# A change to a kernel

A Trainium2 kernel in raw Bass. Each change is traced through the code before it is run; then its result is given, and at the end why.

## The inputs

From the reference program:

~~~python
D_MODEL = 1024
BATCH = 1
SEQ = 1024
DEPTH = 1
DEC_BATCH = 1
DEC_SEQ = 1024
PAST_LEN = 128
HEAD_DIM = 64
HEADS_PER_GROUP = 4
ATTN_PATTERNS = ((128, 1), (512, 4), (2048, 16))
N_ATTN_HEADS = HEADS_PER_GROUP * len(ATTN_PATTERNS)
ATTN_WIDTH = N_ATTN_HEADS * HEAD_DIM
ATTN_OUT_WIDTH = HEADS_PER_GROUP * HEAD_DIM
ROPE_DIM = HEAD_DIM // 4
ROPE_THETA = 500000.0
POOL_WINDOWS = (2, 4, 8, 16)
POOL_WIDTH = D_MODEL // 2
POOL_GROUP = POOL_WIDTH // len(POOL_WINDOWS)
IN_WIDTH = POOL_WIDTH + 3 * ATTN_WIDTH
D_FF = -(-8 * D_MODEL // (3 * 256)) * 256
BLOCK_Q = 64
NORM_EPS = 1e-6
kernel_name = "gated_pool_dilated_attn_encoder"
_drawn_inputs = setup_inputs
def setup_inputs(seed: int = 0) -> dict:
    key = jax.random.key(seed)
    ks = jax.random.split(key, 18)
    f32 = jnp.float32
    def dense(k, shape, fan_in):
        return jax.random.normal(k, shape, f32) * (fan_in ** -0.5)
    def gain(k, shape):
        return 1.0 + 0.05 * jax.random.normal(k, shape, f32)
    return {
        "x_prompt": jax.random.normal(ks[0], (BATCH, SEQ, D_MODEL), f32),
        "x_sample": jax.random.normal(ks[1], (DEC_BATCH, DEC_SEQ, D_MODEL), f32),
        "norm_mix": gain(ks[2], (DEPTH, D_MODEL)),
        "w_in": dense(ks[3], (DEPTH, D_MODEL, IN_WIDTH), D_MODEL),
        "pool_maps": dense(ks[4], (DEPTH, len(POOL_WINDOWS), POOL_GROUP, POOL_GROUP), POOL_GROUP),
        "pool_scale": gain(ks[5], (DEPTH, POOL_WIDTH)),
        "w_up_pool": dense(ks[6], (DEPTH, POOL_WIDTH, D_MODEL), POOL_WIDTH),
        "w_up_attn": dense(ks[7], (DEPTH, ATTN_OUT_WIDTH, D_MODEL), ATTN_OUT_WIDTH),
        "w_gate": dense(ks[8], (DEPTH, D_MODEL, 2 * D_MODEL), D_MODEL),
        "b_gate": 0.02 * jax.random.normal(ks[9], (DEPTH, 2 * D_MODEL), f32),
        "w_out": dense(ks[10], (DEPTH, D_MODEL, D_MODEL), D_MODEL),
        "norm_ffn": gain(ks[11], (DEPTH, D_MODEL)),
        "w_ffn_gate": dense(ks[12], (DEPTH, D_MODEL, D_FF), D_MODEL),
        "w_ffn_up": dense(ks[13], (DEPTH, D_MODEL, D_FF), D_MODEL),
        "w_ffn_down": dense(ks[14], (DEPTH, D_FF, D_MODEL), D_FF),
        "norm_final": gain(ks[15], (D_MODEL,)),
    }
def setup_inputs(seed=0):
    import zlib
    import numpy as np
    out = dict(_drawn_inputs(seed))
    spreads = {}
    factors = {'b_gate': 8.0}
    for name, (base, spread) in spreads.items():
        noise = np.random.default_rng([zlib.crc32(name.encode()), seed]).standard_normal(out[name].shape)
        drawn = base * np.exp(spread * noise) if base else spread * noise
        out[name] = __import__('jax').numpy.asarray(drawn.astype(out[name].dtype))
    for name, factor in factors.items():
        out[name] = (out[name] * factor).astype(out[name].dtype)
    return out
~~~

## The kernel

This version passes the check below. Parts that the changes do not touch are left out, as marked.

~~~python
from contextlib import ExitStack
import numpy as np
import concourse.bass as bass
from concourse import mybir
F32 = mybir.dt.float32
F32R = mybir.dt.float32r
ALU = mybir.AluOpType
ACT = mybir.ActivationFunctionType
AX_X = mybir.AxisListType.X
P = 128
SEQS, T, D = 2, 1024, 1024
KD = D // P
TT = T // P
H2 = 512
HEAD, HPG, GROUPS = 64, 4, 3
# ... lines 16 to 19 left out
POOL_GROUPS = 4
# ... lines 21 to 24 left out
REC = 2 * HEAD + 4
UNITS = 2 * TT
BIG = 3.0e38
CREDIT = {"bank_full": 3, "w_ready": 1, "p_ready": 1, "y_sum": 1, "y_ready": 2, "x_added": 8,
          "out_stored0": 16, "out_stored1": 16}
N_V = (11, 8, 8)
PER_SEQ = {
# ... lines 32 to 44 stand in the diff
def due(name, s, n):
    step = 16 if name in DMA_SEMS else 1
    return s * (PER_SEQ[name] * step) + (CREDIT.get(name, 0) + n * step)
# ... lines 48 to 51 left out
def window(g, b):
# ... lines 53 to 58 left out
    if g == 1:
        r = b // 2
        return 256 * r, 256, (2 * r, 2 * r + 1), 1 + b % 2
# ... lines 62 to 68 stand in the diff
    for n in range(len(tiles) // 4):
        steps += tiles[4 * n:4 * n + 4] + values[3 * n:3 * n + 3]
# ... lines 71 to 85 stand in the diff
        self.job, self.before = {}, {}
        self.reader = [("x_added", b + 1 - 8) for b in range(8)]
# ... lines 88 to 106 stand in the diff
        self.fills = [n + GATE_STEPS * GATE_FILLS for n in self.fills]
        self.reader = [("x_added", 16 * GATE_STEPS + b + 1 - 8) for b in range(8)]
        self.norm(2)
        self.ffn0 = list(self.fills)
        self.total = [n + FFN_STEPS * FFN_FILLS for n in self.fills]
    def norm(self, which):
        for t in range(TT):
# ... lines 114 to 119 stand in the diff
            self.take(("proj", g, j), bank, "rope_read", 8 * g + j + 1)
        else:
            self.take(("proj", g, j), bank, "v_ready", sum(N_V[:g]) + j - 8 + 1)
    def take(self, name, bank, sem, count):
        self.fills[bank] += 1
        self.job[name] = (bank, self.fills[bank])
        self.before[name] = self.reader[bank]
        self.reader[bank] = (sem, count)
GATE_STEPS, GATE_FILLS = 4, 4
FFN_STEPS, FFN_FILLS = FF_TILES // 2, 3
PLAN = Plan()
CHUNKS = []
for _g in range(GROUPS):
# ... lines 133 to 146 stand in the diff
        return j % 2, j // 2
    return j // 2, j % 2
class Chain:
    def __init__(self, eng, sem):
        self.eng, self.sem, self.base, self.n = eng, sem, 0, 0
    def link(self, ins):
        self.n += 1
        ins.then_inc(self.sem, 1)
        self.eng.wait_ge(self.sem, self.base + self.n)
# ... lines 156 to 162 left out
def encoder(nc, x, w_in, maps, w_up_pool, w_up_attn, w_gate, w_out, w_fg, w_fu, w_fd,
# ... lines 164 to 166 left out
    with ctx:
# ... lines 168 to 170 left out
        def at(name, offset, shape, dt=F32):
            return nc.alloc_sbuf_tensor_at(name, [P] + shape, dt, offset=base + offset)
        h_hi, h_lo = at("h_hi", 0, [KD, T], F32R), at("h_lo", 32768, [KD, T], F32R)
        SLOT = 65536
        w_hi = [at(f"w_hi{s}", SLOT + 8192 * s, [D], F32R) for s in range(4)]
        w_lo = [at(f"w_lo{s}", SLOT + 8192 * s + 4096, [D], F32R) for s in range(4)]
        raw = [at(f"raw{r}", SLOT + 32768 + 4096 * r, [D]) for r in range(2)]
# ... lines 178 to 194 stand in the diff
        r_sh, r_c, r_s = (at(f"rope_t{i}", MR + 27648 + 2048 * i, [H2]) for i in range(3))
        o_st = at("o_st", MR + 33792, [4, REC])
        pw0, pw1, pooled = (at("pw0", MR + 35904, [1040]), at("pw1", MR + 40064, [1040]),
                            at("pooled", MR + 44224, [T]))
        mix_hi, mix_lo = at("mix_hi", MR, [4, T], F32R), at("mix_lo", MR + 16384, [4, T], F32R)
# ... lines 200 to 203 left out
        SR = MR + 49152
        act_t = at("act_t", SR, [3, H2])
        off = [SR + 6144]
        def small(name, shape):
            n = int(np.prod(shape)) * 4
            o = off[0]
            off[0] = o + (n + 31) // 32 * 32
            return at(name, o, shape)
        ident_sb = small("ident_sb", [P])
        g_mix, g_ffn = small("g_mix", [KD]), small("g_ffn", [KD])
# ... lines 214 to 221 stand in the diff
        raw_in = [sem(f"raw_in{r}") for r in range(2)]
        w_ready = [sem(f"w_ready{s}") for s in range(4)]
        w_hi_done, zeroed, eps_set, const_in, dve_chain = (
# ... lines 225 to 236 stand in the diff
            return s * PLAN.total[b] + (CREDIT["bank_full"] + n)
        def split_by(s, slot, n):
            return s * (F_TOTAL if slot < 2 else D_TOTAL) + (CREDIT["w_ready"] + n)
# ... lines 240 to 316 left out
        def _(pool):
            chain = Chain(pool, w_hi_done)
# ... lines 319 to 322 left out
            def split(s, r, n_raw, slot, width=D):
# ... lines 324 to 326 left out
                nc.gpsimd.tensor_tensor(w_lo[slot][:, 0:width], raw[r][:, 0:width],
                                        w_hi[slot][:, 0:width].bitcast(F32), ALU.subtract
                                        ).then_inc(w_ready[slot], 1)
            SPLITS = len(CHUNKS) + 8 * GATE_STEPS + 6 * FFN_STEPS
            with pool.Fori(0, SEQS) as s:
                saved = chain.enter(s, SPLITS)
                last_use = {}
                for c, (slot, what, job) in enumerate(CHUNKS):
                    if slot in last_use:
                        b, n = PLAN.job[last_use[slot]]
                        pool.wait_ge(bank_full[b], filled(s, b, n))
                    else:
                        b, n = ((5, -2), (7, -2), (0, 0), (7, 0))[slot]
# ... lines 340 to 355 stand in the diff
                    gate_use(3, 1)
                    split(s, 0, r0 + 3, 0)
                    gate_use(5, 1)
                    split(s, 1, r0 + 3, 1, 6 * P)
                    gate_use(7, 1)
                    split(s, 0, r0 + 4, 0)
                    gate_use(3, 2)
                    split(s, 1, r0 + 4, 1)
                    gate_use(0, 0)
                    split(s, 0, r0 + 5, 2)
                    gate_use(7, 0)
                    split(s, 1, r0 + 5, 3)
                    chain.leave(inner, GATE_STEPS, 8)
                with pool.Fori(0, FFN_STEPS) as i:
                    inner = chain.enter(i, 6)
                    def ffn_use(b, n):
                        pool.wait_ge(bank_full[b], filled(s, b, PLAN.ffn0[b] + i * FFN_FILLS + n))
# ... lines 373 to 388 left out
        def _(pe):
            for b in range(8):
                pe.sem_inc(bank_full[b], CREDIT["bank_full"])
            pe.wait_ge(const_in, 16 * 6)
            def col_job(bank, slot, half, ks, first, last, rhs=(h_hi, h_lo), w0=0):
                o = ps[:, bank, :]
                for k in ks:
# ... lines 396 to 400 left out
                    ins = nc.tensor.matmul(o, wl, rh, start=False, stop=(k == last))
# ... lines 402 to 406 left out
            def v_job(bank, g, v, ks):
                o = ps[:, bank, 0:256]
                first = v_tokens(g)[v]
                for k in ks:
                    slot, kk = 2 + k // 4, k % 4
# ... lines 412 to 416 left out
                    ins = nc.tensor.matmul(o, ll, rh, start=False, stop=(k == KD - 1))
                if ks[-1] == KD - 1:
                    ins.then_inc(bank_full[bank], 1)
            def proj_steps(s, job, ks):
                j, bank = job[-1], PLAN.job[job][0]
                if ks[0] == 0:
# ... lines 423 to 445 stand in the diff
                    for half in range(2):
                        b = PLAN.job[f"n{which}", t, half][0]
                        reader, n = PLAN.before[f"n{which}", t, half]
                        pe.wait_ge(sems[reader], due(reader, s, n))
                        for k in range(4):
                            c = (4 * half + k) * P
                            ins = nc.tensor.transpose(ps[:, b, k * P:(k + 1) * P], xn[:, t % 2, c:c + P],
                                                      ident_sb[:, :])
                        ins.then_inc(bank_full[b], 1)
            def scores(s, unit):
                g, u = unit // UNITS, unit % UNITS
                pair, b = u // TT, u % TT
                lo, wid, _, _ = window(g, b)
                if u == 0:
                    pe.wait_ge(qk_ready, due("qk_ready", s, 8 * (g + 1)))
                for h in range(2):
                    bank = PLAN.job["s", unit, h][0]
                    reader, n = PLAN.before["s", unit, h]
# ... lines 464 to 501 left out
            def row_step(s, n_w, n_y, n_x, reader):
                for rnd in range(2):
                    for j in range(2):
# ... lines 505 to 507 left out
                        for b in range(8):
# ... lines 509 to 514 left out
                            tok, col = slice(t * P, (t + 1) * P), slice(n * H2, (n + 1) * H2)
                            nc.tensor.matmul(o, y_hi[j][:, tok], w_hi[2 + j][:, col], start=(j == 0), stop=False)
                            nc.tensor.matmul(o, y_hi[j][:, tok], w_lo[2 + j][:, col], start=False, stop=False)
                            ins = nc.tensor.matmul(o, y_lo[j][:, tok], w_hi[2 + j][:, col],
                                                   start=False, stop=(j == 1))
                            if j == 1:
                                ins.then_inc(bank_full[b], 1)
            with pe.Fori(0, SEQS) as s:
                norm_transposes(s, 1, range(5))
                for n, t in enumerate((5, 6, 7)):
                    proj_steps(s, ("proj", 0, n // 2), range(4 * (n % 2), 4 * (n % 2) + 4))
                    norm_transposes(s, 1, [t])
                proj_steps(s, ("proj", 0, 1), range(4, 8))
                for j in range(2, 8 + N_V[0]):
                    proj_steps(s, ("proj", 0, j), range(KD))
                for unit in range(GROUPS * UNITS + 1):
# ... lines 531 to 574 stand in the diff
                        counts = [(1, 1, 2), (2, 3, 3)][j]
                        f = i * 2 + (j - 1)
                        def bank_read(b, name, n):
                            if j == 0:
                                pe.wait_ge(x_added, due("x_added", s, i * 16 + (b + 1 - 8)))
                            else:
                                pe.wait_ge(sems[name], due(name, s, n))
                        for c in range(3):
                            pe.wait_ge(w_ready[slots[c]], split_by(s, slots[c], i * F_GATE + (F_PROJ + counts[c])))
# ... lines 584 to 595 left out
                    last = i * 2 + 1
                    reader = ([(name, last * 2 + (half + 1)) for name in ("a_read", "b_read") for half in range(2)]
# ... lines 598 to 615 left out
        def _(act):
            act.sem_inc(p_ready, CREDIT["p_ready"])
# ... lines 618 to 640 left out
            def exp_unit(s, unit):
# ... lines 642 to 644 left out
                for h in range(2):
                    ins = nc.scalar.activation(prob[:, u % 2, h, 0:wid], masked[:, h, 0:wid], ACT.Exp,
                                               bias=o_st[:, u % 4, 2 * HEAD + h:2 * HEAD + h + 1],
                                               scale=HEAD ** -0.5,
                                               accum_out=o_st[:, u % 4, 2 * HEAD + 2 + h:2 * HEAD + 3 + h])
                ins.then_inc(p_ready, 1)
            def evict_probs(s, unit):
                wid = window(unit // UNITS, unit % TT)[1]
                b, n = PLAN.job["pt", unit]
                act.wait_ge(bank_full[b], filled(s, b, n))
                nc.scalar.copy(probT[:, 0:2 * wid // P, :],
                               ps[:, b, 0:2 * wid].rearrange("p (n q) -> p n q", q=P)
                               ).then_inc(pt_ready, 1)
            def evict_unit(s, unit):
                g, u = unit // UNITS, unit % UNITS
                b, n = PLAN.job["o", unit]
                act.wait_ge(bank_full[b], filled(s, b, n))
                nc.scalar.copy(o_st[:, u % 4, 0:2 * HEAD], ps[:, b, 0:2 * HEAD]).then_inc(o_ready, 1)
                act.wait_ge(o_ready, due("o_ready", s, unit + 1))
                pair, qb = u // TT, u % TT
                by_res = scratch[2 * g + pair].rearrange("(i r) c -> r i c", r=DIL[g])
                n = T // DIL[g] // P
# ... lines 667 to 674 stand in the diff
                for dst, src in ((rope_sb[:, :, :], rope), (masks_sb[:, :, :], masks), (diag_sb[:, :], diag)):
                    act.dma_start(dst, src).then_inc(tab_in, 16)
                for t in range(TT + 1):
# ... lines 678 to 686 left out
                for unit in range(GROUPS * UNITS + 1):
# ... lines 688 to 691 left out
                    if unit:
                        evict_unit(s, unit - 1)
                        for job in done(3 * unit - 1, 3 * unit + 1):
                            if job[0] == "u":
# ... lines 696 to 723 stand in the diff
                    for j in range(2):
                        f = i * 2 + j
                        nc.scalar.copy(b_now[:, :], b_g[:, :].rearrange("p (g f) -> p f g", g=2)[:, bass.ds(f, 1), :]
                                       .rearrange("p a g -> p (a g)")).then_inc(bias_ready, 1)
                        act.wait_ge(bias_ready, due("bias_ready", s, f + 1))
                        for half in range(2):
                            act.wait_ge(bank_full[4 + half], filled(s, 4 + half, i * GATE_FILLS + (PLAN.gate0[4 + half] + j + 1)))
                            act.wait_ge(y_ready, due("y_ready", s, f * 2 + (half - 1)))
                            nc.scalar.activation(act_t[:, half, :], ps[:, 4 + half, :], ACT.Sigmoid,
                                                 bias=b_now[:, 0:1]).then_inc(sig_ready, 1)
                        for half in range(2):
                            act.wait_ge(bank_full[6 + half], filled(s, 6 + half, i * GATE_FILLS + (PLAN.gate0[6 + half] + j + 1)))
                            act.wait_ge(y_sum, due("y_sum", s, f * 2 + half))
                            nc.scalar.activation(act_t[:, 2, :], ps[:, 6 + half, :], ACT.Sigmoid,
                                                 bias=b_now[:, 1:2]).then_inc(sig_ready, 1)
# ... lines 739 to 772 left out
        def _(dve):
            dve.sem_inc(y_sum, CREDIT["y_sum"])
# ... lines 775 to 822 left out
            def softmax_unit(s, unit):
                _, wid, _, m = window(unit // UNITS, unit % TT)
                for h in range(2):
                    b, n = PLAN.job["s", unit, h]
                    dve.wait_ge(bank_full[b], filled(s, b, n))
                n = unit
                dve.wait_ge(p_ready, due("p_ready", s, n))
                mask = diag_sb[:, 0:wid] if m == 3 else masks_sb[:, m, 0:wid]
                V_.tensor_tensor(masked[:, :, 0:wid], ps[:, 4:6, 0:wid],
                                 mask.unsqueeze(1).broadcast_to([P, 2, wid]), ALU.add
                                 ).then_inc(s_read, 1)
                dve.wait_ge(s_read, due("s_read", s, n + 1))
                chain.link(V_.reduce_max(mx[:, :], masked[:, :, 0:wid], AX_X))
                if n >= 4:
# ... lines 837 to 906 stand in the diff
                    dve.wait_ge(bank_full[b], filled(s, b, i * fills_step + (fills0[b] + first + idx // 8 + 1)))
                    xs = X[:, t, n * H2:(n + 1) * H2]
                    V_.tensor_tensor(xs, xs, ps[:, b, :], ALU.add).then_inc(x_added, 1)
            def y_low(s, j, half, n):
                dve.wait_ge(yhi_ready, due("yhi_ready", s, n))
                tok = slice(half * H2, (half + 1) * H2)
                V_.tensor_tensor(y_lo[j][:, tok], act_t[:, half, :], y_hi[j][:, tok].bitcast(F32), ALU.subtract
                                 ).then_inc(y_ready, 1)
            with dve.Fori(0, SEQS) as s:
# ... lines 916 to 919 left out
                    rope_job(s, 0, j)
                for unit in range(GROUPS * UNITS):
                    softmax_unit(s, unit)
# ... lines 923 to 938 stand in the diff
                        for half in range(2):
                            dve.wait_ge(sig_ready, due("sig_ready", s, f * 4 + (half + 1)))
                            a = act_t[:, half, :]
                            V_.tensor_tensor(a, a, ps[:, half, :], ALU.mult).then_inc(a_read, 1)
                        for half in range(2):
                            dve.wait_ge(sig_ready, due("sig_ready", s, f * 4 + (half + 3)))
                            c = act_t[:, 2, :]
                            V_.tensor_tensor(c, c, ps[:, 2 + half, :], ALU.mult).then_inc(b_read, 1)
                            dve.wait_ge(b_read, due("b_read", s, f * 2 + (half + 1)))
                            a = act_t[:, half, :]
                            V_.tensor_tensor(a, a, c, ALU.add).then_inc(y_sum, 1)
# ... lines 950 to 994 left out
    return rope, masks.astype(np.float32), diag.astype(np.float32), np.eye(P, dtype=np.float32), edge
# ... lines 996 to 1011 left out
    scratch = nc.dram_tensor("records", (2 * GROUPS, T, REC), F32, kind="Internal").ap()
# ... lines 1013 to 1017 left out
~~~

## The check

Each version is built for the chip and then run in the instruction-level simulator with its race detector on. The run must end, and the outputs must be finite and agree with the reference within bounds. A version can fail by a data race, a semaphore race, a deadlock, NaN or inf, wrong values, a read of memory that it has not written, or a refusal by the build. The simulator fills memory that was never written with NaN and refuses most reads of bytes that still belong to an earlier tile.

## Change 1, to the kernel above

~~~diff
--- before.py
+++ after.py
@@ -32,13 +32,13 @@
     "ss_ready": 24, "std_ready": 24, "xn_ready": 16, "htmp_ready": 32, "hhi_ready": 32, "h_ready": 32,
     "rope_read": 24, "qk_ready": 24, "v_ready": sum(N_V), "s_read": 48, "negmax_ready": 48, "p_ready": 48,
     "pt_ready": 48, "o_ready": 48, "u_ready": 8, "pooled_ready": 4, "pool_hi_ready": 4, "pool_ready": 4,
-    "mixed_ready": 8, "diff_ready": 8, "weight_ready": 8, "mtok_ready": 8, "mhi_ready": 4, "mT_ready": 4,
+    "mix_read": 8, "mix_hi_ready": 4, "mixed_ready": 4, "diff_ready": 2, "weight_ready": 2, "merged": 2, "mhi_ready": 4, "mT_ready": 4,
     "a_read": 16, "b_read": 16, "sig_ready": 76, "y_sum": 60, "yhi_ready": 60, "y_ready": 60,
     "x_added": 240, "fin_ready": 8, "bias_ready": 8,
 }
 DMA_SEMS = {"tab_in": 3, "gfin_in": 1}
 DMA_SEMS.update({f"x_in{t}": 2 for t in range(TT)})
-DMA_SEMS.update({f"rec_in{t}": 2 for t in range(4)})
+DMA_SEMS.update({"rec_in0": 4, "rec_in1": 4})
 DMA_SEMS.update({f"o_stored{n}": 12 for n in range(4)})
 DMA_SEMS.update({"out_stored0": 4, "out_stored1": 4})
 PER_SEQ.update(DMA_SEMS)
@@ -62,7 +62,7 @@
     return P * b, P, (b,), 3
 def phase_steps(g):
     if g == GROUPS - 1:
-        return [(("u", j), k) for j in range(8) for k in range(KD)]
+        return [(("u", j), k) for j in reversed(range(8)) for k in range(KD)]
     tiles = [(("proj", g + 1, j), k) for j in range(8) for k in range(KD)]
     values = [(("proj", g + 1, 8 + v), k) for v in range(N_V[g + 1]) for k in range(KD)]
     steps, tiles = tiles[:2 * KD], tiles[2 * KD:]
@@ -71,15 +71,25 @@
     return steps + values[len(tiles) // 4 * 3:]
 def cut(g):
     steps = phase_steps(g)
+    n_parts = 3 * UNITS if g < GROUPS - 1 else 3 * (UNITS - 2)
     cost = [1 if job[0] == "proj" and job[2] >= 8 else 2 for job, _ in steps]
     total, parts, at_time = sum(cost), [[] for _ in range(3 * UNITS)], 0
     for step, c in zip(steps, cost):
-        parts[at_time * 3 * UNITS // total].append(step)
+        parts[at_time * n_parts // total].append(step)
         at_time += c
     return parts
-PARTS = [p for g in range(3) for p in cut(g)]
+PARTS = [p for g in range(GROUPS) for p in cut(g)] + [[], [], []]
 def done(first, last):
     return [job for p in PARTS[max(first, 0):last + 1] for job, k in p if k == KD - 1]
+LAST = (GROUPS - 1) * UNITS
+POOL_DVE = {LAST + 4: [("add", 3, 0, 1)], LAST + 5: [("add", 3, 2, 3)], LAST + 6: [("mean", 3)],
+            LAST + 8: [("lo", 3), ("add", 2, 0, 0)], LAST + 9: [("add", 2, 1, 2)], LAST + 10: [("mean", 2)],
+            LAST + 11: [("add", 1, 0, 0)], LAST + 12: [("lo", 2), ("add", 1, 1, 1)], LAST + 13: [("mean", 1)],
+            LAST + 15: [("lo", 1), ("add", 0, 0, 0)]}
+POOL_ACT = {LAST + 7: 3, LAST + 11: 2, LAST + 14: 1}
+for _g, _n in ((3, 9), (2, 13), (1, 16)):
+    for _h in range(2):
+        PARTS[3 * (LAST + _n) + _h].append((("mix", 2 * _g + _h), KD - 1))
 class Plan:
     def __init__(self):
         self.fills = [0] * 8
@@ -88,19 +98,23 @@
         self.norm(1)
         for j in range(8 + N_V[0]):
             self.proj(0, j)
-        for n in range(GROUPS * UNITS):
-            for h in range(2):
-                self.take(("s", n, h), 4 + h, "s_read", n + 1)
-            self.take(("pt", n), 6, "pt_ready", n + 1)
-            self.take(("o", n), 7, "o_ready", n + 1)
+        for n in range(GROUPS * UNITS + 1):
+            if n < GROUPS * UNITS:
+                for h in range(2):
+                    self.take(("s", n, h), 4 + h, "s_read", n + 1)
+            if n:
+                self.take(("pt", n - 1), 6, "pt_ready", n)
+                self.take(("o", n - 1), 7, "o_ready", n)
             for part in PARTS[3 * n:3 * n + 3]:
                 for job, k in part:
-                    if k == 0 and job[0] == "proj":
+                    if job[0] == "mix":
+                        self.mix(job[1])
+                    elif k == 0 and job[0] == "proj":
                         self.proj(job[1], job[2])
                     elif k == 0:
-                        self.take(job, job[1] % 4, "u_ready", job[1] + 1)
-        for j in range(8):
-            self.take(("mix", j), j, "mixed_ready", j + 1)
+                        self.take(job, 1 - job[1] % 2, "u_ready", 8 - job[1])
+        for j in range(2):
+            self.mix(j)
         for j in range(4):
             self.take(("mt", j), 4 + j, "mT_ready", j + 1)
         self.gate0 = list(self.fills)
@@ -114,6 +128,8 @@
             for half in range(2):
                 self.take((f"n{which}", t, half), 2 * (t % 4) + half, "htmp_ready",
                           16 * (which - 1) + 2 * t + half + 1)
+    def mix(self, j):
+        self.take(("mix", j), 2 + j % 2, "mix_read", 2 * (3 - j // 2) + j % 2 + 1)
     def proj(self, g, j):
         bank = j % 2 if j < 8 or g and j >= 14 else 2 + j % 2
         if j < 8:
@@ -133,14 +149,14 @@
     CHUNKS += [(0, ("q", _g, 0), ("proj", _g, 2 if _g == 0 else 1)), (1, ("q", _g, 1), ("proj", _g, 3)),
                (2, ("v", _g, 0), ("proj", _g, 7 + N_V[_g])), (3, ("v", _g, 1), ("proj", _g, 7 + N_V[_g])),
                (0, ("k", _g, 0), ("proj", _g, 5)), (1, ("k", _g, 1), ("proj", _g, 7))]
-CHUNKS += [(_g % 2, ("u", _g), ("u", 2 * _g + 1)) for _g in range(POOL_GROUPS)]
-CHUNKS += [(0, ("maps", 0), ("mix", 3)), (1, ("maps", 1), ("mix", 7))]
+CHUNKS += [(1 - _g % 2, ("u", _g), ("u", 2 * _g)) for _g in reversed(range(POOL_GROUPS))]
+CHUNKS += [(0, ("maps", 1), ("mix", 5)), (1, ("maps", 0), ("mix", 1))]
 F_PROJ, F_GATE, F_FFN = sum(c[0] == 0 for c in CHUNKS), 3, 2
 D_PROJ = sum(c[0] == 2 for c in CHUNKS)
 F_TOTAL = F_PROJ + F_GATE * GATE_STEPS + F_FFN * FFN_STEPS
 D_TOTAL = D_PROJ + GATE_STEPS + FFN_STEPS
 RAW_PROJ = len(CHUNKS) // 2
-DVE_STEPS = 194
+DVE_STEPS = 129
 RAW_TOTAL = RAW_PROJ + 5 * GATE_STEPS + 3 * FFN_STEPS
 def order(g, j):
     if g == 0 and j < 4:
@@ -178,17 +194,16 @@
         XR = SLOT + 40960
         X = at("X", XR, [TT, D])
         qk = [at("qk_even", XR, [4, T]), at("qk_odd", XR + 16384, [4, T])]
-        pool_hi, pool_lo = at("pool_hi", XR, [T], F32R), at("pool_lo", XR + 4096, [T], F32R)
-        mtok = at("mtok", XR + 8192, [TT, 256])
-        U = at("U", XR + 16384, [POOL_GROUPS, T])
-        rec = at("rec", XR + 16384, [4, 6, REC])
+        U = at("U", XR + 16384, [POOL_GROUPS, T + 16])
         YR = XR + 32768
         y_hi = [at(f"y_hi{j}", YR + 8192 * j, [T], F32R) for j in range(2)]
         y_lo = [at(f"y_lo{j}", YR + 8192 * j + 4096, [T], F32R) for j in range(2)]
         rope_sb = at("rope_sb", YR, [2, T])
+        rec = [at("rec0", XR, [4, 6, REC]), at("rec1", YR + 512, [4, 6, REC])]
         masks_sb, diag_sb = at("masks_sb", YR + 8192, [3, 256]), at("diag_sb", YR + 11264, [P])
         MR = YR + 16384
         V = [at("V_even", MR, [11, 256]), at("V_odd", MR + 11264, [8, 256])]
+        pool_hi, pool_lo = at("pool_hi", MR + 11264, [T], F32R), at("pool_lo", MR + 15360, [T], F32R)
         masked = at("masked", MR + 19456, [2, 256])
         prob = at("prob", MR + 21504, [2, 2, 256])
         probT = at("probT", MR + 25600, [4, P])
@@ -214,8 +229,8 @@
         p_scale, b_g, edge_sb = small("p_scale", [4]), small("b_g", [16]), small("edge_sb", [4, 16])
         zero, eps, b_now = small("zero", [1]), small("eps", [1]), small("b_now", [2])
         ss, std, rstd, mx = small("ss", [2]), small("std", [2]), small("rstd", [2]), small("mx", [2])
-        mn, d3, e3, wd = small("mn", [4]), small("d3", [3, 4]), small("e3", [3, 4]), small("wd", [3, 4])
-        den, rden, coef = small("den", [4]), small("rden", [4]), small("coef", [3, 4])
+        mn, den, rden = (at(name, SR + 64 * i, [16]) for i, name in enumerate(("mn", "den", "rden")))
+        d3, e3, wd, coef = (at(name, SR + 192 * (i + 1), [3, 16]) for i, name in enumerate(("d3", "e3", "wd", "coef")))
         assert base + off[0] <= nc.sbuf_usable_end
         ps = ctx.enter_context(nc.psum_tensor("ps", [P, 8, H2], F32))
         bank_full = [sem(f"bank_full{b}") for b in range(8)]
@@ -225,12 +240,12 @@
             sem(n) for n in ("w_hi_done", "zeroed", "eps_set", "const_in", "dve_chain"))
         sems = {name: sem(name) for name in PER_SEQ}
         (ss_ready, std_ready, xn_ready, htmp_ready, hhi_ready, h_ready, rope_read, qk_ready, v_ready, s_read,
-         negmax_ready, p_ready, pt_ready, o_ready, u_ready, pooled_ready, pool_hi_ready, pool_ready, mixed_ready,
-         diff_ready, weight_ready, mtok_ready, mhi_ready, mT_ready, a_read, b_read, sig_ready, y_sum, yhi_ready,
+         negmax_ready, p_ready, pt_ready, o_ready, u_ready, pooled_ready, pool_hi_ready, pool_ready, mix_read,
+         mix_hi_ready, mixed_ready, diff_ready, weight_ready, merged, mhi_ready, mT_ready, a_read, b_read, sig_ready, y_sum, yhi_ready,
          y_ready, x_added, fin_ready, bias_ready, tab_in, gfin_in) = (
             sems[name] for name in PER_SEQ if not name[-1].isdigit())
         x_in = [sems[f"x_in{t}"] for t in range(TT)]
-        rec_in = [sems[f"rec_in{t}"] for t in range(4)]
+        rec_in = [sems[f"rec_in{t}"] for t in range(2)]
         o_stored = [sems[f"o_stored{t}"] for t in range(4)]
         out_stored = [sems[f"out_stored{t}"] for t in range(2)]
         def filled(s, b, n):
@@ -340,16 +355,20 @@
                         pool.wait_ge(bank_full[b], filled(s, b, n))
                     last_use[slot] = job
                     split(s, c % 2, c // 2 + 1, slot, 2 * P if what[0] == "maps" else D)
+                for g in range(POOL_GROUPS):
+                    pool.wait_ge(mix_hi_ready, due("mix_hi_ready", s, g + 1))
+                    nc.gpsimd.tensor_tensor(mix_lo[:, g, :], U[:, g, 8:8 + T], mix_hi[:, g, :].bitcast(F32),
+                                            ALU.subtract).then_inc(mixed_ready, 1)
                 with pool.Fori(0, GATE_STEPS) as i:
                     inner = chain.enter(i, 8)
                     def gate_use(b, n):
                         pool.wait_ge(bank_full[b], filled(s, b, PLAN.gate0[b] + i * GATE_FILLS + n))
                     r0 = RAW_PROJ + i * 5
-                    b, n = PLAN.job["mix", 3]
+                    b, n = PLAN.job["mix", 5]
                     pool.wait_ge(bank_full[b], filled(s, b, n))
                     gate_use(5, -2)
                     split(s, 0, r0 + 2, 0, 6 * P)
-                    b, n = PLAN.job["mix", 7]
+                    b, n = PLAN.job["mix", 1]
                     pool.wait_ge(bank_full[b], filled(s, b, n))
                     gate_use(7, -2)
                     split(s, 1, r0 + 1, 1)
@@ -423,23 +442,44 @@
                     reader, n = PLAN.before[job]
                     pe.wait_ge(sems[reader], due(reader, s, n))
                 if job[0] == "u":
-                    tile, half, chunks = j // 2, j % 2, 2 * GROUPS
+                    tile, half, chunks = 3 - j // 2, j % 2, 2 * GROUPS
+                    begins = half == 1
                 elif j < 8:
                     (tile, half), chunks = order(job[1], j), 2 * job[1]
+                    begins = half == 0
                 else:
                     if ks[0] == 0:
                         pe.wait_ge(w_ready[2], split_by(s, 2, job[1] + 1))
                         pe.wait_ge(w_ready[3], split_by(s, 3, job[1] + 1))
                     v_job(bank, job[1], j - 8, ks)
                     return
-                if ks[0] == 0 and half == 0:
+                if ks[0] == 0 and begins:
                     pe.wait_ge(w_ready[tile % 2], split_by(s, tile % 2, chunks + tile // 2 + 1))
                 if job in (("proj", 0, 0), ("proj", 0, 2)) and ks[0] == 0:
                     pe.wait_ge(h_ready, due("h_ready", s, 8 * (half + 1)))
                 col_job(bank, tile % 2, half, ks, 0, KD - 1)
             def projections(s, part):
                 for job, k in PARTS[part]:
-                    proj_steps(s, job, [k])
+                    if job[0] == "mix":
+                        mix_job(s, job[1])
+                    else:
+                        proj_steps(s, job, [k])
+            def mix_job(s, j):
+                g, half = j // 2, j % 2
+                b = PLAN.job["mix", j][0]
+                reader, n = PLAN.before["mix", j]
+                pe.wait_ge(sems[reader], due(reader, s, n))
+                slot = 1 - g // 2
+                if half == 0:
+                    pe.wait_ge(pool_ready, due("pool_ready", s, POOL_GROUPS - g))
+                    if g % 2:
+                        pe.wait_ge(w_ready[slot], split_by(s, slot, F_PROJ))
+                o, m = ps[:, b, :], slice((g % 2) * P, (g % 2 + 1) * P)
+                tok = slice(half * H2, (half + 1) * H2)
+                nc.tensor.matmul(o, w_hi[slot][:, m], pool_hi[:, tok], start=True, stop=False)
+                nc.tensor.matmul(o, w_hi[slot][:, m], pool_lo[:, tok], start=False, stop=False)
+                nc.tensor.matmul(o, w_lo[slot][:, m], pool_hi[:, tok], start=False, stop=True
+                                 ).then_inc(bank_full[b], 1)
             def norm_transposes(s, which, tiles):
                 for t in tiles:
                     pe.wait_ge(xn_ready, due("xn_ready", s, 8 * (which - 1) + t + 1))
@@ -531,44 +571,28 @@
                     busy = unit < GROUPS * UNITS
                     if busy:
                         scores(s, unit)
-                        projections(s, 3 * unit)
+                    projections(s, 3 * unit)
                     if unit:
                         prob_transposes(s, unit - 1)
-                    if busy:
-                        projections(s, 3 * unit + 1)
+                    projections(s, 3 * unit + 1)
                     if unit:
                         prob_v(s, unit - 1)
-                    if busy:
-                        projections(s, 3 * unit + 2)
-                for j in range(8):
-                    g, half = j // 2, j % 2
-                    b = PLAN.job["mix", j][0]
-                    reader, n = PLAN.before["mix", j]
-                    pe.wait_ge(sems[reader], due(reader, s, n))
-                    if half == 0:
-                        pe.wait_ge(pool_ready, due("pool_ready", s, g + 1))
-                        if g % 2 == 0:
-                            pe.wait_ge(w_ready[g // 2], split_by(s, g // 2, F_PROJ))
-                    o, m = ps[:, b, :], slice((g % 2) * P, (g % 2 + 1) * P)
-                    tok = slice(half * H2, (half + 1) * H2)
-                    nc.tensor.matmul(o, w_hi[g // 2][:, m], pool_hi[:, tok], start=True, stop=False)
-                    nc.tensor.matmul(o, w_hi[g // 2][:, m], pool_lo[:, tok], start=False, stop=False)
-                    nc.tensor.matmul(o, w_lo[g // 2][:, m], pool_hi[:, tok], start=False, stop=True
-                                     ).then_inc(bank_full[b], 1)
-                for t in range(TT):
-                    pe.wait_ge(mtok_ready, due("mtok_ready", s, t + 1))
+                    projections(s, 3 * unit + 2)
+                for half in range(2):
+                    mix_job(s, half)
+                for batch in range(2):
+                    pe.wait_ge(merged, due("merged", s, batch + 1))
                     for pair in range(2):
-                        job = ("mt", 2 * (t // 4) + pair)
+                        job = ("mt", 2 * batch + pair)
                         b = PLAN.job[job][0]
-                        if t % 4 == 0:
-                            reader, n = PLAN.before[job]
-                            pe.wait_ge(sems[reader], due(reader, s, n))
-                        ins = nc.tensor.transpose(ps[:, b, (t % 4) * P:(t % 4 + 1) * P],
-                                                  mtok[:, t, pair * P:(pair + 1) * P], ident_sb[:, :])
-                        if t % 4 == 3:
-                            ins.then_inc(bank_full[b], 1)
+                        reader, n = PLAN.before[job]
+                        pe.wait_ge(sems[reader], due(reader, s, n))
+                        for t in range(4):
+                            ins = nc.tensor.transpose(ps[:, b, t * P:(t + 1) * P],
+                                                      rec[batch][:, t, pair, 0:2 * HEAD], ident_sb[:, :])
+                        ins.then_inc(bank_full[b], 1)
                 with pe.Fori(0, GATE_STEPS) as i:
-                    pe.wait_ge(mixed_ready, due("mixed_ready", s, 8))
+                    pe.wait_ge(mixed_ready, due("mixed_ready", s, POOL_GROUPS))
                     pe.wait_ge(mT_ready, due("mT_ready", s, 4))
                     for j in range(2):
                         slots = [(3 * j + c) % 2 for c in range(3)]
@@ -667,8 +691,17 @@
                 act.dma_start(by_res[qb // n, (qb % n) * P:(qb % n + 1) * P, :], o_st[:, u % 4, :]
                               ).then_inc(o_stored[u % 4], 16)
             def load_rec(s, t):
-                act.dma_start(rec[:, t % 4, :, :], scratch[:, t * P:(t + 1) * P, :].rearrange("q t c -> t q c")
-                              ).then_inc(rec_in[t % 4], 16)
+                act.dma_start(rec[t // 4][:, t % 4, :, :], scratch[:, t * P:(t + 1) * P, :].rearrange("q t c -> t q c")
+                              ).then_inc(rec_in[t // 4], 16)
+            def evict_mix(s, j):
+                g, half = j // 2, j % 2
+                b, n = PLAN.job["mix", j]
+                act.wait_ge(bank_full[b], filled(s, b, n))
+                nc.scalar.activation(U[:, g, 8 + half * H2:8 + (half + 1) * H2], ps[:, b, :], ACT.Identity,
+                                     scale=p_scale[:, g:g + 1]).then_inc(mix_read, 1)
+            def round_pooled(s, g):
+                act.wait_ge(pooled_ready, due("pooled_ready", s, POOL_GROUPS - g))
+                nc.scalar.copy(pool_hi[:, :], pooled[:, :]).then_inc(pool_hi_ready, 1)
             with act.Fori(0, SEQS) as s:
                 for t in range(TT):
                     act.dma_start(X[:, t, :], x_t[s, t]).then_inc(x_in[t], 16)
@@ -696,28 +729,33 @@
                                 b, n = PLAN.job[job]
                                 j = job[1]
                                 act.wait_ge(bank_full[b], filled(s, b, n))
-                                nc.scalar.copy(U[:, j // 2, (j % 2) * H2:(j % 2 + 1) * H2], ps[:, b, :]
+                                nc.scalar.copy(U[:, j // 2, 8 + (j % 2) * H2:8 + (j % 2 + 1) * H2], ps[:, b, :]
                                                ).then_inc(u_ready, 1)
+                            elif job[0] == "mix":
+                                evict_mix(s, job[1])
                             elif job[2] >= 8:
                                 evict_v(s, job[1], job[2] - 8)
-                for g in range(POOL_GROUPS):
-                    act.wait_ge(pooled_ready, due("pooled_ready", s, g + 1))
-                    nc.scalar.copy(pool_hi[:, :], pooled[:, :]).then_inc(pool_hi_ready, 1)
+                    if unit in POOL_ACT:
+                        round_pooled(s, POOL_ACT[unit])
+                round_pooled(s, 0)
                 for n in range(4):
                     act.wait_ge(o_stored[n], due(f"o_stored{n}", s, 12))
-                for t in range(4):
+                for t in range(TT):
                     load_rec(s, t)
-                for t in range(TT):
-                    act.wait_ge(diff_ready, due("diff_ready", s, t + 1))
+                for half in range(2):
+                    evict_mix(s, half)
+                for g in range(POOL_GROUPS):
+                    act.wait_ge(mix_read, due("mix_read", s, 8))
+                    nc.scalar.copy(mix_hi[:, g, :], U[:, g, 8:8 + T]).then_inc(mix_hi_ready, 1)
+                for batch in range(2):
+                    act.wait_ge(diff_ready, due("diff_ready", s, batch + 1))
                     nc.scalar.activation(e3[:, :, :], d3[:, :, :], ACT.Exp).then_inc(weight_ready, 1)
-                    if t < 4:
-                        act.wait_ge(mtok_ready, due("mtok_ready", s, t + 1))
-                        load_rec(s, t + 4)
                 for j in range(4):
                     b, n = PLAN.job["mt", j]
                     act.wait_ge(bank_full[b], filled(s, b, n))
                     nc.scalar.copy(m_hi[:, j % 2, (j // 2) * H2:(j // 2 + 1) * H2], ps[:, b, :]
                                    ).then_inc(mhi_ready, 1)
+                act.wait_ge(mixed_ready, due("mixed_ready", s, POOL_GROUPS))
                 for t in range(TT):
                     act.dma_start(X[:, t, :], x_t[s, t]).then_inc(x_in[t], 16)
                 with act.Fori(0, GATE_STEPS) as i:
@@ -837,70 +875,59 @@
                     dve.wait_ge(o_stored[n % 4], due(f"o_stored{n % 4}", s, n // 4))
                 V_.tensor_scalar(o_st[:, n % 4, 2 * HEAD:2 * HEAD + 2], mx[:, :], -HEAD ** -0.5, None, ALU.mult
                                  ).then_inc(negmax_ready, 1)
-            def evict_mix(s, g):
-                for half in range(2):
-                    b, n = PLAN.job["mix", 2 * g + half]
-                    dve.wait_ge(bank_full[b], filled(s, b, n))
-                    tok = slice(half * H2, (half + 1) * H2)
-                    chain.link(V_.tensor_scalar(mix_hi[:, g, tok], ps[:, b, :], p_scale[:, g:g + 1], None, ALU.mult))
-                    V_.scalar_tensor_tensor(out=mix_lo[:, g, tok], in0=ps[:, b, :], scalar=p_scale[:, g:g + 1],
-                                            in1=mix_hi[:, g, tok].bitcast(F32), op0=ALU.mult, op1=ALU.subtract
-                                            ).then_inc(mixed_ready, 1)
-            def pool_windows(s, g):
-                w = 2 << g
-                dve.wait_ge(u_ready, due("u_ready", s, 2 * (g + 1)))
-                V_.memset(pw0[:, 0:8], 0.0)
-                V_.memset(pw0[:, 1032:1040], 0.0)
-                chain.link(V_.tensor_copy(pw0[:, 8:1032], U[:, g, :]))
-                cur, nxt, n = pw0, pw1, 1040
-                for k in range(g + 1):
-                    n -= 1 << k
-                    chain.link(V_.tensor_tensor(nxt[:, 0:n], cur[:, 0:n], cur[:, (1 << k):n + (1 << k)], ALU.add))
-                    cur, nxt = nxt, cur
-                a = 8 - w // 2
-                V_.tensor_tensor(cur[:, a:a + 8], cur[:, a:a + 8], edge_sb[:, g, 0:8], ALU.mult)
-                chain.link(V_.tensor_tensor(cur[:, a + 1016:a + 1024], cur[:, a + 1016:a + 1024],
-                                            edge_sb[:, g, 8:16], ALU.mult))
-                if g:
-                    evict_mix(s, g - 1)
-                V_.scalar_tensor_tensor(out=pooled[:, :], in0=cur[:, a:a + T], scalar=1.0 / w, in1=U[:, g, :],
-                                        op0=ALU.mult, op1=ALU.subtract).then_inc(pooled_ready, 1)
-                dve.wait_ge(pool_hi_ready, due("pool_hi_ready", s, g + 1))
-                V_.tensor_tensor(pool_lo[:, :], pooled[:, :], pool_hi[:, :].bitcast(F32), ALU.subtract
-                                 ).then_inc(pool_ready, 1)
-            def merge(s, t):
-                dve.wait_ge(rec_in[t % 4], due(f"rec_in{t % 4}", s, t // 4 + 1))
-                r = rec[:, t % 4, :, :]
+            def pool_stage(s, what, g, first=0, last=0):
+                n_before = POOL_GROUPS - g
+                w, a = 2 << g, 8 - (1 << g)
+                sums = [U[:, g, :], pw1, pw0, pw1, pw0]
+                if what == "add":
+                    if first == 0:
+                        dve.wait_ge(u_ready, due("u_ready", s, 2 * n_before))
+                    for k in range(first, last + 1):
+                        n = T + 16 - (2 << k) + 1
+                        chain.link(V_.tensor_tensor(sums[k + 1][:, 0:n], sums[k][:, 0:n],
+                                                    sums[k][:, (1 << k):n + (1 << k)], ALU.add))
+                elif what == "mean":
+                    cur = sums[g + 1]
+                    V_.tensor_tensor(cur[:, a:a + 8], cur[:, a:a + 8], edge_sb[:, g, 0:8], ALU.mult)
+                    chain.link(V_.tensor_tensor(cur[:, a + 1016:a + 1024], cur[:, a + 1016:a + 1024],
+                                                edge_sb[:, g, 8:16], ALU.mult))
+                    V_.scalar_tensor_tensor(out=pooled[:, :], in0=cur[:, a:a + T], scalar=1.0 / w,
+                                            in1=U[:, g, 8:8 + T], op0=ALU.mult, op1=ALU.subtract
+                                            ).then_inc(pooled_ready, 1)
+                else:
+                    dve.wait_ge(pool_hi_ready, due("pool_hi_ready", s, n_before))
+                    V_.tensor_tensor(pool_lo[:, :], pooled[:, :], pool_hi[:, :].bitcast(F32), ALU.subtract
+                                     ).then_inc(pool_ready, 1)
+            def merge(s, batch):
+                dve.wait_ge(rec_in[batch], due(f"rec_in{batch}", s, 4))
+                r = rec[batch]
                 def heads(a):
-                    return a.rearrange("p (q h) -> p q h", q=2)
-                neg = [r[:, 2 * g:2 * g + 2, 2 * HEAD:2 * HEAD + 2] for g in range(GROUPS)]
-                dens = [r[:, 2 * g:2 * g + 2, 2 * HEAD + 2:2 * HEAD + 4] for g in range(GROUPS)]
+                    return a.rearrange("p (t q h) -> p t q h", q=2, h=2)
+                neg = [r[:, :, 2 * g:2 * g + 2, 2 * HEAD:2 * HEAD + 2] for g in range(GROUPS)]
+                dens = [r[:, :, 2 * g:2 * g + 2, 2 * HEAD + 2:2 * HEAD + 4] for g in range(GROUPS)]
                 chain.link(V_.tensor_tensor(heads(mn[:, :]), neg[0], neg[1], ALU.min))
                 chain.link(V_.tensor_tensor(heads(mn[:, :]), heads(mn[:, :]), neg[2], ALU.min))
                 for g in range(GROUPS):
                     ins = V_.tensor_tensor(heads(d3[:, g, :]), heads(mn[:, :]), neg[g], ALU.subtract)
                 ins.then_inc(diff_ready, 1)
-                dve.wait_ge(weight_ready, due("weight_ready", s, t + 1))
+                dve.wait_ge(weight_ready, due("weight_ready", s, batch + 1))
                 for g in range(GROUPS):
                     ins = V_.tensor_tensor(heads(wd[:, g, :]), heads(e3[:, g, :]), dens[g], ALU.mult)
                 chain.link(ins)
                 chain.link(V_.tensor_tensor(den[:, :], wd[:, 0, :], wd[:, 1, :], ALU.add))
                 chain.link(V_.tensor_tensor(den[:, :], den[:, :], wd[:, 2, :], ALU.add))
                 chain.link(V_.reciprocal(rden[:, :], den[:, :]))
-                chain.link(V_.tensor_tensor(coef[:, :, :], e3[:, :, :], rden[:, :].unsqueeze(1).broadcast_to([P, 3, 4]),
-                                            ALU.mult))
-                o = [[r[:, 2 * g + q, 0:2 * HEAD].rearrange("p (h e) -> p h e", h=2) for q in range(2)]
-                     for g in range(GROUPS)]
+                chain.link(V_.tensor_tensor(coef[:, :, :], e3[:, :, :],
+                                            rden[:, :].unsqueeze(1).broadcast_to([P, 3, 16]), ALU.mult))
                 for g in range(GROUPS):
                     for q in range(2):
-                        ins = V_.tensor_tensor(o[g][q], o[g][q],
-                                               coef[:, g, 2 * q:2 * q + 2].unsqueeze(2).broadcast_to([P, 2, HEAD]),
-                                               ALU.mult)
+                        o = r[:, :, 2 * g + q, 0:2 * HEAD].rearrange("p t (h e) -> p t h e", h=2)
+                        c = heads(coef[:, g, :])[:, :, q, :].unsqueeze(3).broadcast_to([P, 4, 2, HEAD])
+                        ins = V_.tensor_tensor(o, o, c, ALU.mult)
                 chain.link(ins)
-                chain.link(V_.tensor_tensor(r[:, 0:2, 0:2 * HEAD], r[:, 0:2, 0:2 * HEAD], r[:, 2:4, 0:2 * HEAD],
-                                            ALU.add))
-                V_.tensor_tensor(mtok[:, t, :].rearrange("p (q c) -> p q c", q=2), r[:, 0:2, 0:2 * HEAD],
-                                 r[:, 4:6, 0:2 * HEAD], ALU.add).then_inc(mtok_ready, 1)
+                total = r[:, :, 0:2, 0:2 * HEAD]
+                chain.link(V_.tensor_tensor(total, total, r[:, :, 2:4, 0:2 * HEAD], ALU.add))
+                V_.tensor_tensor(total, total, r[:, :, 4:6, 0:2 * HEAD], ALU.add).then_inc(merged, 1)
             def add_rows(s, i, fills0, fills_step, first):
                 for idx in range(16):
                     b, t, n = idx % 8, idx // 2, idx % 2
@@ -923,16 +950,22 @@
                     for job in done(3 * unit - 3, 3 * unit - 1):
                         if job[0] == "proj" and job[2] < 8:
                             rope_job(s, job[1], job[2])
-                for g in range(POOL_GROUPS):
-                    pool_windows(s, g)
-                evict_mix(s, POOL_GROUPS - 1)
-                for t in range(TT):
-                    merge(s, t)
-                for j in range(4):
+                    if unit == LAST:
+                        V_.memset(U[:, :, 0:8], 0.0)
+                        chain.link(V_.memset(U[:, :, 8 + T:16 + T], 0.0))
+                    for stage in POOL_DVE.get(unit, ()):
+                        pool_stage(s, *stage)
+                pool_stage(s, "mean", 0)
+                pool_stage(s, "lo", 0)
+                def merged_low(j):
                     dve.wait_ge(mhi_ready, due("mhi_ready", s, j + 1))
                     tok = slice((j // 2) * H2, (j // 2 + 1) * H2)
                     V_.tensor_tensor(m_lo[:, j % 2, tok], ps[:, 4 + j, :], m_hi[:, j % 2, tok].bitcast(F32),
                                      ALU.subtract).then_inc(mT_ready, 1)
+                merge(s, 0)
+                merge(s, 1)
+                for j in range(4):
+                    merged_low(j)
                 with dve.Fori(0, GATE_STEPS) as i:
                     for j in range(2):
                         f = i * 2 + j
~~~

### Trace

1. Hunks in order, no judgement.
 - `PER_SEQ`: `mix_read` 8, `mix_hi_ready` 4, `mixed_ready` 4, `diff_ready`/`weight_ready`/`merged` 2; `rec_in` becomes two semaphores of four DMAs.
 - `phase_steps`/`cut`: u jobs run 7 down to 0, over the first 42 of 48 parts of group 2.
 - `POOL_DVE`, `POOL_ACT` and the mix entries in `PARTS` put pooling and mixes inside the attention loop.
 - `Plan`: pt/o taken one unit later; u on banks 1 and 0; mix on banks 2 and 3.
 - `CHUNKS`: u weights g=3..0 on slots 0,1,0,1; maps 1 on slot 0, maps 0 on slot 1.
 - Memory: `U` gets 16 pad columns, `rec` splits in two, `pool_hi`/`pool_lo` move over `V_odd`, merge scratch moves into `act_t`.
 - Pool: computes `mix_lo` and has new release jobs.
 - PE: `mix_job` inside `projections`; transposes from `rec`.
 - ACT: `evict_mix`, `round_pooled`, rounding of `mix_hi`, batched weights.
 - DVE: `pool_stage`, batched `merge`, memset of the pads.

2. Placement of `U`. It starts at XR+16384 and takes 4·1040·4 = 16640 bytes, so it ends at YR+256. It covers `qk_odd` and the first 256 bytes of `rope_sb`. Is either still read when the DVE clears the pads at `unit == LAST`? `softmax_unit(LAST)` has waited for `bank_full` of unit 32's scores. PE issues these after unit 31's, and the Trainium skill states that matmuls complete in program order, so `qk_odd` is free. Group 2's rope jobs precede the memset in the DVE loop. `rec1` starts at YR+512, past `U`. No clash.

3. `pool_hi`/`pool_lo` take MR+11264..MR+19456, exactly the 8192 bytes of `V_odd`. The last `V_odd` reader is `prob_v` of unit 31, issued in trip 32. The first write is ACT's trip `LAST + 7` = 39, after `pooled_ready`. ACT has by then evicted unit 31's output under `bank_full`. That is ordered.

4. u jobs. For j=7: tile 3−3=0, slot 0, `begins` since half=1, wait for 6+0+1=7 splits. The chunk `("u", 3)` is on slot 1−3%2=0 as its seventh. For j=5: tile 1, slot 1, seventh. For j=3: tile 2, slot 0, wait for eight, chunk `("u", 1)`. For j=1: slot 1, eight. Weights and release jobs `("u", 2g)` agree with the reversed order.

5. Total per slot: six q/k chunks, two u chunks, one maps chunk, so `F_PROJ` = 9. The ninth split of slot 0 is `("maps", 1)`; `mix_job` of g=3 uses slot 1−3//2=0 and waits `split_by(s, slot, F_PROJ)`. The name and slot agree. What must happen before Pool makes that ninth split?

6. Pool's loop does `b, n = PLAN.job[last_use[slot]]` and `pool.wait_ge(bank_full[b], filled(s, b, n))`. For maps 1 on slot 0 the last use is the g=1 u chunk, whose job is `("u", 2)`, on bank 1−2%2=1. So the ninth slot-0 split follows the finish of u2. Bank 1 in this phase is filled by u6, u4, u2, u0 only, so no other job can supply that count early.

7. When does PE finish u2, and when does it reach mix 6? Phase 2 has 64 steps, each of cost 2, total 128, `n_parts` = 3·14 = 42. Step i lands in part 2i·42//128.
 - u7 is steps 0..7; its last lands in 588//128 = 4.
 - u6's last, i=15: 1260//128 = 9.
 - u3 is steps 32..39; its last lands in 3276//128 = 25.
 - u2 is the sixth job, steps 40..47: i=40 gives 3360//128 = 26, i=42 gives 3528//128 = 27, i=43 gives 3612//128 = 28, i=47 gives 3948//128 = 30.
 - u0's last, i=63: 5292//128 = 41.
 So u2 runs over parts 26 to 30, and its `bank_full` increment, at k = KD−1, is in part 30.

8. The mix entries: `((3, 9), (2, 13), (1, 16))` with `PARTS[3 * (LAST + _n) + _h]`. For g=3, mix 6 goes to relative part 27 and mix 7 to part 28, appended after the u step there. PE thus issues, in part 27, the u2 step i=42 and then `mix_job(s, 6)`.

9. In `mix_job(s, 6)`: j=6, g=3, half=0, so `pe.wait_ge(w_ready[0], split_by(0, 0, 9))`, nine splits beyond the credit. Pool has done eight; the ninth waits for u2. PE's u2 steps k=3..7 (i=43..47) stand behind the wait in PE's own stream, in parts 28 to 30. PE waits for Pool, and Pool waits for PE.

10. Could anything else raise `w_ready[0]`? `split` increments it once, and `CREDIT["w_ready"]` is already added inside `split_by`. Lines 240 to 316 are left out, but the same counting makes u3 wait for eight and the gate wait for `F_PROJ + counts`, so nine means the maps. Could Pool skip its wait? `slot in last_use` is true for slot 0 by then. The cycle is closed in the first sequence, s=0.

11. Does an earlier wait stop the run before that? DVE's `("add", 3, 0, 1)` in trip LAST+4 needs `u_ready` 2. u6 ends in part 9, unit LAST+3, and ACT evicts it through `done(3 * unit - 1, 3 * unit + 1)` in trip LAST+3. The mean in LAST+6, ACT's rounding in LAST+7 and `("lo", 3)` in LAST+8 follow in order, so `pool_ready` 1 for mix 6 is met. PE reaches the map wait with the rest satisfied.

12. The other mixes: mix 4 and 5 in parts 39 and 40 need no map wait because g%2=0. Mix 2 is in trip LAST+16, the added tail part, after u0 in part 41, so maps 0 on slot 1 would arrive. Only g=3 is too early.

13. Remaining places, briefly. `rec0` and `rec1` are loaded after all `o_stored` waits. `mix_hi` is written after `mix_read` 8. X is reloaded after `mixed_ready` and the four mt banks. `mn`..`coef` end at SR+960 inside `act_t`, whose gate writes follow the mt waits. GpSimd's `mix_lo` operands are all SBUF. No nearer fault shows.

14. Weighing: the cycle between PE's wait for maps 1 in part 27 and Pool's wait for u2, which PE finishes in part 30, holds on every schedule because both streams are in order. The forecast is that the run stops in trip LAST+9 of sequence 0, with PE, Pool and then the engines behind them waiting for ever.

Verdict before the run: it deadlocks (chance of passing: 4 in 100).

### Result

The version deadlocked.

~~~text
DeadlockException: Deadlock detected!
simulate(): machine quiescent with 12 timeline(s) still parked — deadlock:
  Core 0: PL waits for PE, PE waits for PL.
  The program has branches, so an instruction said to be still to come may never run.
  Core 0: PL is stuck at I-8305 (FusedRegOps, just before kernel.py:340): bank_full1 (Sem101) is 21 and must be >= 22. PE I-897 (Matmult, kernel.py:492) adds 1 on each pass of its loop, and PE is stuck in that loop at I-3371; 28 more instructions would add to it.
  Core 0: PE is stuck at I-3371 (Matmult, kernel.py:479): w_ready0 (Sem110) is 9 and must be >= 10. PL I-363 (TensorTensor, kernel.py:342) adds 1 on each pass of its loop, and PL is stuck in that loop at I-8305; 13 more instructions would add to it.
  Core 0: SP is stuck at I-8273 (FusedRegOps, just before kernel.py:304): w_ready0 (Sem110) is 9 and must be >= 10. PL I-363 (TensorTensor, kernel.py:342) adds 1 on each pass of its loop, and PL is stuck in that loop at I-8305; 13 more instructions would add to it.
  Core 0: DVE is stuck at I-7438 (EventSemaphore, just before kernel.py:869): bank_full4 (Sem104) is 47 and must
~~~

## Trying a fix

Steps 6 to 9 found it: `bank_full1`, 21 of 22, is Pool's wait for u2; `w_ready0`, 9 of 10, is PE's for maps 1. SP follows; DVE's line is cut. Mixes 6 and 7 must follow part 30 and precede `round_pooled(s, 2)` in `LAST + 11`.

~~~diff
--- before.py
+++ after.py
@@ -88,5 +88,5 @@
             LAST + 15: [("lo", 1), ("add", 0, 0, 0)]}
 POOL_ACT = {LAST + 7: 3, LAST + 11: 2, LAST + 14: 1}
-for _g, _n in ((3, 9), (2, 13), (1, 16)):
+for _g, _n in ((3, 11), (2, 13), (1, 16)):
     for _h in range(2):
         PARTS[3 * (LAST + _n) + _h].append((("mix", 2 * _g + _h), KD - 1))
~~~

Mixes 6 and 7 move to parts 33 and 34, so PE finishes u2 before it waits for maps 1. ACT evicts both in trip `LAST + 11`, before that trip rounds group 2 into `pool_hi`; the order of fills on banks 2 and 3 stays. The risk is a second fault in the merge or the reused memory, which the deadlock hid. The 129 chain steps agree by count, so a pass is likelier. Chance of passing: 83 in 100.

The patched version passed the check.

The pass confirms the cure: PE now finishes u2 before it waits for maps 1. It was not run on a chip. No wait is added; mixes 6 and 7 merely give up two trips of the earlier start. "must follow part 30" is too strong: part 30 itself would do, since `append` puts the mix behind u2's last step there. No other printed mix needs moving.

## Why change 1 failed

The rule comes from the code: each engine runs its stream in order, so a wait must not need an increment that depends on a later instruction of the same stream. Before the change PE's maps wait stood after the attention loop, when every u job had been issued. The Trainium skill's hang page lists unsatisfiable waits as a cause of hangs, so a chip would hang too (not run).

The trace in hindsight. The forecast was right. Steps 6 to 9 decided it, and they hold. The message also settles step 10's doubt about left-out lines, since it names Pool's I-363 and counts 13 more instructions that add to `w_ready0`, which together match the 9 + 3 + 2 splits of slot 0 in Pool's code, and step 11's, since PE stopped at the maps wait and not earlier. Step 12 is borne out: the patched version moves only the g=3 mixes and passes. The failing run stopped before the merge, so it left step 13 and the `rec1` part of step 2 untested; the patched version ran through them, and the check found no fault.

To carry over. When work is moved earlier in one engine's stream, follow each wait it brings to the engine that must meet it, and check that this engine is not waiting, directly or through other engines, for an instruction the move has left behind it.
